# A change to a kernel

A Trainium2 kernel in raw Bass. Each change is traced through the code before it is run; then its result is given, and at the end why.

## The inputs

From the reference program:

~~~python
D_MODEL = 1024
BATCH = 1
SEQ = 1024
DEPTH = 2
DEC_BATCH = 1
DEC_SEQ = 64
PAST_LEN = 256
CHUNK = 64
N_MIXERS = 2
N_LRU_LAYERS = (DEPTH + 1) // 2
N_RWKV_LAYERS = DEPTH // 2
LRU_WIDTH = D_MODEL
LRU_BLOCKS = 8
LRU_BLOCK_DIM = LRU_WIDTH // LRU_BLOCKS
LRU_CONV = 4
LRU_C = 8.0
RWKV_HEAD = 64
RWKV_HEADS = D_MODEL // RWKV_HEAD
DECAY_LORA = 64
AAA_LORA = 64
GATE_LORA = 128
D_FF = 3 * D_MODEL
FFN_CONV = 3
RMS_EPS = 1e-6
GN_EPS = 64e-5
kernel_name = 'hybrid_rglru_rwkv7_convffn_stream_step'
~~~

The reference program's inputs, by name, type and shape:

~~~text
x_prompt: float32 [1, 1024, 1024]
x_sample: float32 [1, 64, 1024]
state_lru_conv: float32 [1, 1, 3, 1024]
state_lru_h: float32 [1, 1, 1024]
state_rwkv_shift: float32 [1, 1, 1024]
state_rwkv_wkv: float32 [1, 1, 16, 64, 64]
state_ffn_conv: float32 [2, 1, 2, 6144]
norm_mix: float32 [2, 1024]
norm_ffn: float32 [2, 1024]
norm_final: float32 [1024]
lru_w_x: float32 [1, 1024, 1024]
lru_b_x: float32 [1, 1024]
lru_w_y: float32 [1, 1024, 1024]
lru_b_y: float32 [1, 1024]
lru_conv_w: float32 [1, 4, 1024]
lru_conv_b: float32 [1, 1024]
lru_ga_w: float32 [1, 8, 128, 128]
lru_ga_b: float32 [1, 8, 128]
lru_gx_w: float32 [1, 8, 128, 128]
lru_gx_b: float32 [1, 8, 128]
lru_lambda: float32 [1, 1024]
lru_w_out: float32 [1, 1024, 1024]
lru_b_out: float32 [1, 1024]
rw_mu: float32 [1, 6, 1024]
rw_w_r: float32 [1, 1024, 1024]
rw_w_k: float32 [1, 1024, 1024]
rw_w_v: float32 [1, 1024, 1024]
rw_w_o: float32 [1, 1024, 1024]
rw_w0: float32 [1, 1024]
rw_w1: float32 [1, 1024, 64]
rw_w2: float32 [1, 64, 1024]
rw_a0: float32 [1, 1024]
rw_a1: float32 [1, 1024, 64]
rw_a2: float32 [1, 64, 1024]
rw_g1: float32 [1, 1024, 128]
rw_g2: float32 [1, 128, 1024]
rw_k_k: float32 [1, 1024]
rw_k_a: float32 [1, 1024]
rw_r_k: float32 [1, 16, 64]
rw_ln_w: float32 [1, 1024]
rw_ln_b: float32 [1, 1024]
ffn_w_up: float32 [2, 1024, 6144]
ffn_conv_w: float32 [2, 3, 6144]
ffn_conv_b: float32 [2, 6144]
ffn_w_down: float32 [2, 3072, 1024]
~~~

## The kernel

This version passes the check below. Parts that the changes do not touch are left out, as marked.

~~~python
from contextlib import ExitStack
import numpy as np
import concourse.bass as bass
from concourse import mybir
ALU = mybir.AluOpType
ACT = mybir.ActivationFunctionType
F32 = mybir.dt.float32
F32R = mybir.dt.float32r
P = 128
D = 1024
KT = D // P
SEQ, DEC = 1024, 64
GAP = 4
SAMPLE = SEQ + GAP
COLS = SAMPLE + DEC
HIST = SAMPLE - 1
CH = 3
CW = COLS // CH
PAD = 4
ROW = PAD + COLS
# ... lines 21 to 43 left out
VEC = ["mix0", "mix1", "ffn0", "ffn1", "final", "b_x", "b_y", "cw0", "cw1", "cw2", "cw3", "cb",
       "ga_b", "gx_b", "lam", "b_out", "h0", "lc0", "lc1", "lc2", "shift",
       "mu0", "mu1", "mu2", "mu3", "mu4", "mu5", "w0", "a0"]
VAT = {name: n * KT for n, name in enumerate(VEC)}
# ... lines 48 to 53 left out
PRIMED = ("dma_fs1", "dma_m1", "dma_m2", "dma_state")
class Tally:
    def __init__(self, eng, sems):
        self.eng, self.sems = eng, sems
        self.n, self.latest, self.turn, self.per = {}, None, None, {}
    def at(self, name, n):
        unit = 16 if name.startswith("dma_") else 1
        n += name in PRIMED
        assert n > 0, name
        per = self.per.get(name, 0) if self.turn is not None else 0
        return self.sems[name], self.turn * (unit * per) + unit * n if per else unit * n
    def next(self, name, k=1):
        self.n[name] = self.n.get(name, 0) + k
        return self.at(name, self.n[name])
    def own(self):
        return self.at(self.latest, self.n[self.latest])
    def made(self, name, n=None):
        self.n[name] = self.n.get(name, 0) + 1 if n is None else n
        self.latest = name
        return self.sems[name], 16 if name.startswith("dma_") else 1
    def enter(self, turn, per):
        self.turn, self.per, self.start = turn, per, dict(self.n)
    def leave(self, turns):
        for k, v in self.n.items():
            got = v - self.start.get(k, 0)
            if k in ("taken0", "taken1"):
                self.n[k] += self.per.get(k, 0) * (turns - 1)
                continue
            assert got in (0, self.per.get(k, 0)), (self.eng, k, got)
            if got:
                self.n[k] = self.start.get(k, 0) + got * turns
        self.turn, self.per = None, {}
FFN_TURN = dict(w_lo=12, w_hi=12, dma_w0=6, dma_w1=6, conv=8, hist=8, kept=8, tap=16, gelu=4, p_full=4, p_hi=4,
                p_lo=4, dma_fp0=1, dma_fp1=1, dma_fs0=1, dma_fs1=1, acc_ready=24, taken0=12, taken1=12)
FFN_TURNS = (STEPS - 2) // 2
MIXES = [0, 2, 3]
M_LRU = 1
M_N1 = M_LRU + 4 * KT + LRU_GROUPS * KT
# ... lines 92 to 98 stand in the diff
H_FINAL = 6 * KT
W_FFN1 = N_LRU
W_PROJ = W_FFN1 + N_FFN
W_OUT = W_PROJ + N_PROJ
W_FFN2 = W_OUT + N_OUT
def groups(b, size):
    a, z = BATCHES[b]
    return [(c, min(c + size, z)) for c in range(a, z, size)]
def build(nc, io):
    ctx = ExitStack()
    with ctx:
        base = -(-nc.sbuf_base // 64) * 64
        def at(name, shape, offset, dt=F32):
            return nc.alloc_sbuf_tensor_at(name, [P] + shape, dt, offset=base + offset)
        x_at = 0
        h_at = x_at + KT * COLS * 4
        l_at = h_at + KT * (COLS + 2) * 4
        p_at = l_at + KT * (COLS + 2) * 4
        t_at = p_at + KT * ROW * 4
        w_at = t_at + 8 * ROW * 4
        c_at = w_at + 24576
        X = at("X", [KT, COLS], x_at)
        HH = at("HH", [KT, COLS], h_at, F32R)
        HL = at("HL", [KT, COLS], l_at, F32R)
        HS = at("HS", [KT, COLS + 2], h_at, F32R)
        HSL = at("HSL", [KT, COLS + 2], l_at, F32R)
        PH = at("PH", [4, COLS], p_at, F32R)
        PL = at("PL", [4, COLS], p_at + 4 * COLS * 4, F32R)
        HF = at("HF", [KT, ROW], p_at)
        T = at("T", [8, ROW], t_at)
        TR = at("TR", [8, ROW], t_at, F32R)
        RAW = [at(f"RAW{s}", [KT, P], w_at + 4096 * s) for s in range(2)]
        WH = [at(f"WH{s}", [KT, P], w_at + 8192 + 8192 * s, F32R) for s in range(2)]
        WL = [at(f"WL{s}", [KT, P], w_at + 12288 + 8192 * s, F32R) for s in range(2)]
        o = c_at
        CO = at("CO", [C_LV], o); o += C_LV * 4
        V = at("V", [NV], o); o += NV * 4
        DV = at("DV", [14, KT], o); o += 14 * KT * 4
        GW = [at(f"GW{s}", [2, P], o + 1024 * s) for s in range(2)]; o += 2048
# ... lines 138 to 142 left out
        SR = at("SR", [ROW], o); o += ROW * 4
# ... lines 144 to 148 left out
        MT = at("MT", [NCH, CHUNK], o); o += PACK * 4
        UV = at("UV", [NCH, HEADS, CHUNK], o); o += NCH * 512
        RA = at("RA", [2, 6, CHUNK], o); o += 2 * BW * 4
        W = at("W", [6, CHUNK], o); o += BW * 4
        RT = at("RT", [6, CHUNK], o); o += BW * 4
        PT = at("PT", [6, CHUNK], o); o += BW * 4
        M = at("M", [6, CHUNK], o); o += BW * 4
        B = at("B", [6, CHUNK], o); o += BW * 4
        NN = at("NN", [2, 6, CHUNK], o); o += 2 * BW * 4
        NI = at("NI", [6, CHUNK], o); o += BW * 4
        assert o <= p_at
        o = p_at
        BK = at("BK", [NCH, 2, CHUNK], o); o += NCH * 512
        Y = at("Y", [NCH, CHUNK], o); o += PACK * 4
        BON = at("BON", [PACK], o); o += PACK * 4
        Z1 = at("Z1", [PACK], o); o += PACK * 4
        Z2 = at("Z2", [NCH, CHUNK + 1], o); o += NCH * (CHUNK + 1) * 4
        assert o <= t_at
        o = t_at
        LW = at("LW", [PACK], o); o += PACK * 4
        AA = at("AA", [PACK], o); o += PACK * 4
        GG = at("GG", [PACK], o); o += PACK * 4
        RR = at("RR", [PACK], o); o += PACK * 4
        KK = at("KK", [PACK], o); o += PACK * 4
        X1 = at("X1", [PACK], o); o += PACK * 4
        X2 = at("X2", [PACK], o); o += PACK * 4
        X3 = at("X3", [PACK], o); o += PACK * 4
        assert o <= w_at
        o = w_at + 8192
        VV = at("VV", [PACK], o); o += PACK * 4
        LV = at("LV", [LEVELS, CHUNK], o); o += LEVELS * CHUNK * 4
        IST = at("IST", [CHUNK], o); o += CHUNK * 4
        SCAN = at("SCAN", [BW], o); o += BW * 4
        Q1 = at("Q1", [PACK], o); o += PACK * 4
        SE = [at(f"SE{s}", [CHUNK], o + 256 * s) for s in range(2)]; o += 512
        SS = [at(f"SS{s}", [CHUNK], o + 256 * s) for s in range(2)]; o += 512
        SIN = at("SIN", [CHUNK], o); o += 256
        assert o <= c_at, (o, c_at)
# ... lines 187 to 198 stand in the diff
            s_mean k_cent k_csq s_var k_gln k_grs k_pn k_pt k_padd k_out""".split()
        sems = {n: ctx.enter_context(nc.semaphore(n)) for n in names}
        def vec(name, k):
            c = VAT[name] + k
            return V[:, c:c + 1]
        ONES, MG = CO[:, 0:P], CO[:, C_MG:C_MG + P]
        HALF = [slice(0, CHUNK), slice(CHUNK, P)]
        scr, scrm = io["scratch"], io["scratch_m"]
        def flat(t):
            return t[:, :, :].rearrange("p n c -> p (n c)")
        def mix_row(i):
            return 2 + i % 4 if i < KT else i % KT % 6
        def row3(t):
            return t.rearrange("p (j c) -> p j c", j=CH)
        def tails(t, keep):
            w = COLS - SEQ
            return t[:, SEQ - w:COLS].rearrange("p (s c) -> p s c", s=2)[:, :, w - keep:w]
        def chunks(t):
            return t.rearrange("p (n c) -> p n c", c=CHUNK)
        def pick(t, turn, plus=0):
            if turn is None:
                return t[plus]
            names = " ".join("abcde"[:len(t.shape) - 2])
            return t[bass.ds(turn + plus, 1)].rearrange(f"o p {names} -> (o p) {names}")
        block = ctx.enter_context(nc.Block())
        @block.sync
        def _(sp):
            t = Tally(sp, sems)
            def weight(n, turn=None):
                s = n % 2
                if n >= 2:
                    sp.wait_ge(*t.at("w_lo", n - 1))
                src = io["weights"][n] if turn is None else pick(io["weights"], turn * 12, n)
                sp.dma_start(RAW[s][:, :, :].rearrange("p k c -> p (k c)"), src).then_inc(*t.made(f"dma_w{s}"))
            for j, name in enumerate(PRIMED):
                sp.dma_start(PRIME[:, j, :], io["consts"][:, 0:2]).then_inc(sems[name], 16)
            sp.dma_start(V[:, :], io["vectors"]).then_inc(*t.made("dma_const"))
            sp.dma_start(CO[:, :], io["consts"][:, 0:C_LV]).then_inc(*t.made("dma_const"))
# ... lines 237 to 240 left out
            for q, tile in enumerate((PP, PQ)):
# ... lines 242 to 251 left out
                    weight(n)
                    n += 1
            def ffn(layer, first, convs):
                def step(s, tiles, turn=None):
                    b = s % 2
                    if s:
                        sp.wait_ge(*t.at("conv", convs + 4 * (s - 1)))
                    src = io["ffn_vec"][layer, s] if turn is None else pick(io["ffn_vec"][layer], turn * 2, s)
                    sp.dma_start(FP[b][:, :, :], src).then_inc(*t.made(f"dma_fp{b}"))
                    if s >= 1:
                        keep(s - 1, turn)
                    for q in tiles:
                        weight(q, turn)
                def keep(s, turn=None):
                    sp.wait_ge(*t.next("kept", 4))
                    dst = io["ffn_state"][layer, s] if turn is None else pick(io["ffn_state"][layer], turn * 2, s)
                    sp.dma_start(dst, FS[s % 2][:, :, :, :]).then_inc(*t.made(f"dma_fs{s % 2}"))
                t.n["kept"] = convs_kept[layer]
                w = first + 2
                step(0, range(w, w + 4))
                w += 4
                with sp.Fori(0, FFN_TURNS) as turn:
                    t.enter(turn, FFN_TURN)
                    step(1, range(w, w + 6), turn)
                    step(2, range(w + 6, w + 12), turn)
                    t.leave(FFN_TURNS)
                w += 12 * FFN_TURNS
                step(STEPS - 1, range(w, w + 6))
                keep(STEPS - 1)
                for q in range(w + 6, w + 8):
                    if q < N_TILES:
                        weight(q)
            convs_kept = [2 * KT, 2 * KT + 2 * FT]
            ffn(0, W_FFN1, KT)
            for q in range(W_PROJ + 2, W_OUT):
                weight(q)
            sp.wait_ge(*t.at("acc_ready", M_OUT))
            sp.wait_ge(*t.at("h_lo", 6 * KT // 2))
# ... lines 290 to 297 stand in the diff
            def load(b, f, tile, j, event):
                a, z = BATCHES[b][0] * CHUNK, BATCHES[b][1] * CHUNK
                src = scr[j][f]
                sp.dma_start(tile[:, a:min(z, SEQ)], src[:, a:min(z, SEQ)]).then_inc(*t.made(event))
                if z > SEQ:
                    sp.dma_start(tile[:, SEQ:z], src[:, SAMPLE:COLS]).then_inc(*t.made(event))
            def interval(job):
                if job + 4 < JOBS:
                    f, b = divmod(job + 4, NB)
                    if job >= -1:
                        sp.wait_ge(*t.at("k_g", 8 * (job + 2)))
                        sp.wait_ge(*t.at("k_bonus", job + 2))
                    for tile, j in ((LW, 0), (KK, 4), (AA, 1), (RR, 3), (VV, 5)):
                        load(b, f, tile, j, f"dma_in{b}")
                if 0 <= job < JOBS:
                    f, b = divmod(job, NB)
                    if job:
                        sp.wait_ge(*t.at(f"dma_m{b}", f))
                    load(b, f, GG, 2, f"dma_pq{b}")
                    if b == NB - 1:
                        sp.dma_start(SIN[:, :], io["wkv"][f]).then_inc(*t.made("dma_sin"))
                if job >= 1:
                    f, b = divmod(job - 1, NB)
                    a, z = BATCHES[b][0] * CHUNK, BATCHES[b][1] * CHUNK
                    sp.wait_ge(*t.next("k_out"))
                    sp.dma_start(scrm[f][:, a:z], GG[:, a:z]).then_inc(*t.made(f"dma_m{b}"))
                    if b == NB - 1:
                        sp.wait_ge(*t.next("k_s", NCH))
                        for q in range(2):
                            dst = io["wkv_out"][q][f]
                            sp.dma_start(dst, SE[q][:, :]).then_inc(*t.made("dma_state"))
            for job in range(-4, JOBS - 2):
                interval(job)
            def result(k):
                b = k % 4
                sp.dma_start(T[:, 4 + b, 0:SEQ], scrm[k][:, 0:SEQ]).then_inc(*t.made(f"dma_load{b}"))
                sp.dma_start(T[:, 4 + b, SAMPLE:COLS], scrm[k][:, SEQ:PACK]).then_inc(*t.made(f"dma_load{b}"))
            interval(JOBS - 2)
            interval(JOBS - 1)
            sp.wait_ge(*t.at("m_clear", 1))
# ... lines 338 to 359 left out
        def _(act):
            t = Tally(act, sems)
            def run(out, in_, func, event, bias=0.0, scale=1.0, n=None):
                if t.latest:
                    act.wait_ge(*t.own())
                act.activation(out, in_, func, bias=bias, scale=scale).then_inc(*t.made(event, n))
            def w_hi(n, ready):
# ... lines 367 to 369 left out
                if ready:
                    act.wait_ge(*t.at("acc_ready", ready))
                run(WH[n % 2][:, :, :], RAW[n % 2][:, :, :], ACT.Copy, "w_hi")
            def evacuate(m, out, func, bias=0.0, scale=1.0):
                act.wait_ge(*t.at("acc_ready", m + 1))
                run(out, ACC[m % 2], func, f"taken{m % 2}", bias, scale, m // 2 + 1)
            def norm(m, source, n=None, weights=None):
                for k in range(KT):
# ... lines 378 to 384 left out
                    run(T[:, 3 if k == 0 else 4 + k % 2, 0:COLS], X[:, k, :], ACT.Square, "squared")
# ... lines 386 to 389 left out
                evacuate(m, row3(T[:, 2, 0:COLS]), ACT.Ln, bias=RMS_EPS, scale=1.0 / D)
                run(T[:, 2, 0:COLS], T[:, 2, 0:COLS], ACT.Exp, "rstd", scale=-0.5)
            def h_hi(k, source="h_full", row=None):
                if source:
                    act.wait_ge(*t.next(source))
                run(HH[:, k, :], T[:, 4 + k % 4 if row is None else row, 0:COLS], ACT.Copy, "h_hi")
            act.wait_ge(*t.at("dma_const", 2))
            lam = V[:, VAT["lam"]:VAT["lam"] + KT]
            run(DV[:, 6, :], lam, ACT.Abs, "absv")
            run(DV[:, 6, :], DV[:, 6, :], ACT.Exp, "absv", scale=-1.0)
            run(DV[:, 7, :], lam, ACT.Relu, "absv", scale=-1.0)
# ... lines 401 to 406 left out
            def gates(m, f):
                evacuate(m, row3(R), ACT.Sigmoid, bias=vec("ga_b", f))
                evacuate(m + 1, row3(I), ACT.Sigmoid, bias=vec("gx_b", f))
                if f == 0:
                    act.wait_ge(*t.next("vprep"))
                run(Q, R, ACT.Tanh, "tan", scale=DV[:, 8, f:f + 1])
                run(R, R, ACT.Exp, "tan", scale=DV[:, 12, f:f + 1])
                if f:
                    act.wait_ge(*t.at("p_lo", f))
                run(S, Q, ACT.Sqrt, "root")
            def p_hi(slot, src):
                act.wait_ge(*t.next("p_full"))
                run(PH[:, slot, :], src, ACT.Copy, "p_hi")
            for g in range(LRU_GROUPS):
# ... lines 421 to 424 left out
                evacuate(m, row3(UB), ACT.Identity, bias=vec("b_x", f))
# ... lines 426 to 429 left out
                evacuate(m + 1, row3(UB), ACT.Identity, bias=vec("b_x", f + 1))
                w_hi(n + 3, m + 2)
                evacuate(m + 2, row3(T[:, 2, 0:COLS]), ACT.Gelu_apprx_tanh, bias=vec("b_y", f))
                w_hi(n + 4, m + 3)
                gates(m + 3, f)
                evacuate(m + 5, row3(T[:, 3, 0:COLS]), ACT.Gelu_apprx_tanh, bias=vec("b_y", f + 1))
# ... lines 436 to 447 left out
            def added(m0):
                return lambda k: act.wait_ge(*t.at(f"taken{(m0 + k) % 2}", (m0 + k) // 2 + 1))
            def ffn(m, n):
                def step(s, m, n):
                    for j in range(2):
# ... lines 453 to 456 left out
                        run(gate, gate, ACT.Gelu_apprx_tanh, "gelu")
# ... lines 458 to 468 left out
                with act.Fori(0, FFN_TURNS) as turn:
                    if t.latest:
                        act.wait_ge(*t.own())
# ... lines 472 to 487 left out
            def added_and_shift(k):
                if k in (1, 3):
                    act.wait_ge(*t.next("mu_w"))
                    run(TR[:, 6 + k // 2, 0:D], T[:, k // 2, 0:D], ACT.Copy, "sh_hi")
# ... lines 492 to 494 left out
            m = M_PROJ
            halves, mixed = 0, 0
            def mix_half():
                nonlocal halves
                if halves < len(MIXES) * KT:
                    j, k = MIXES[halves // KT], halves % KT
                    before = (3 * KT + halves - k) // 2
                    name = "h_lo1" if k % 2 else "h_lo"
                    if halves < KT:
                        if halves >= 4:
                            act.wait_ge(*t.at(name, before + k // 2 - 1))
                    elif k == 0:
                        act.wait_ge(*t.at("h_lo", before))
                        act.wait_ge(*t.at("h_lo1", before))
                    elif k >= 6:
                        act.wait_ge(*t.at(name, before + 1))
                    run(T[:, mix_row(halves), 0:COLS], HF[:, k, PAD:ROW], ACT.Copy, "mixhalf", scale=DV[:, j, k:k + 1])
                    halves += 1
            def mix_hi(m, k):
                nonlocal mixed
                if k < KT - 1:
                    act.wait_ge(*t.next("h_used"))
                else:
                    act.wait_ge(*t.at("acc_ready", m + 1))
                h_hi(k, row=mix_row(mixed))
                mixed += 1
                if mixed <= KT - 4 or (mixed > KT and k in (2, 3)):
                    mix_half()
            for k in range(KT):
                act.wait_ge(*t.at("hf", 2 * k + 3))
                run(HS[:, k, :], HF[:, k, PAD - 2:ROW], ACT.Copy, "h_hi")
            for k in range(4):
                mix_half()
            for k in range(KT - 1):
                mix_hi(None, k)
            lora, lora_g = T[:, 6, 0:COLS], T[:, 7, 0:COLS]
            w_hi(n, m + 1)
            half_acc = lambda h: ACC[m % 2][HALF[h]]
            run(row3(lora)[HALF[0]], half_acc(0), ACT.Tanh, "lora")
            run(row3(lora)[HALF[1]], half_acc(1), ACT.Copy, f"taken{m % 2}", n=m // 2 + 1)
            mix_hi(m + 1, KT - 1)
            evacuate(m + 1, row3(lora_g), ACT.Sigmoid)
            run(TR[:, 0, 0:COLS], lora, ACT.Copy, "lora_hi")
            w_hi(n + 1, m + 2)
            act.wait_ge(*t.at("h_lo", 3 * KT // 2 + 3))
# ... lines 540 to 552 stand in the diff
                act.dma_start(scr[j, f], row).then_inc(*t.made(f"dma_spill{b}"))
                t.latest = f"taken{m % 2}"
                spills += 1
            spill(m, 3, 0, ACT.Copy)
            m += 1
# ... lines 558 to 568 stand in the diff
                spill(m, 2, f, ACT.Copy)
                m += 1
            w_hi(n, m)
            n += 1
            for j in range(3, 6):
                for f in range(j == 3, KT):
                    if f == KT - 1 and j < 5:
                        for k in range(KT):
                            mix_hi(m, k)
                    spill(m, j, f, ACT.Copy)
                    if j < 5 and f - (j == 3) < 6:
                        mix_half()
                    m += 1
                    if j < 5 or f < KT - 2:
# ... lines 583 to 590 stand in the diff
                has_p, has_k = 0 <= job + 2 < JOBS, job + 3 < JOBS
                a, z = BATCHES[job % NB]
                la, lz = BATCHES[(job + 1) % NB]
                pb = (job + 2) % NB
                pa, pz = BATCHES[pb]
                lo, hi = pa * CHUNK, pz * CHUNK
                kf, kb = divmod(job + 3, NB)
                klo, khi = BATCHES[kb][0] * CHUNK, BATCHES[kb][1] * CHUNK
                pf, nf = (job + 2) // NB, (job - 1) // NB
                na, nz = BATCHES[(job - 1) % NB]
                q1 = Q1[:, na * CHUNK:nz * CHUNK]
                q, inv = job + 2, job + 1
                def bank(n, chunks_, half=slice(0, P)):
                    return PS[half, n, 0:chunks_ * CHUNK].rearrange("p (n c) -> p n c", c=CHUNK)
                def turned(k):
                    if has_l:
                        act.wait_ge(*t.at("k_mb", MB_ALL * inv + (4 * k if k < LEVELS - 1 else MB_ALL)))
                        run(MT[:, la:lz, :], bank(5, lz - la), ACT.Copy, "k_mtc")
                def scaled_key():
                    if has_k:
                        act.wait_ge(*t.next(f"dma_in{kb}", 10 if kb == NB - 1 else 5))
                        run(X1[:, klo:khi], KK[:, klo:khi], ACT.Copy, "k_kk", scale=PP[:, kf, 0:1])
                def key_square():
                    if has_k:
                        run(X2[:, klo:khi], X1[:, klo:khi], ACT.Square, "k_sq")
                def spread_out():
                    if has_s:
                        act.wait_ge(*t.next("k_ra", 4))
                        run(RA[:, :, 0:z - a, :].rearrange("p s n c -> p s (n c)"), PS[:, 3:5, 0:(z - a) * CHUNK], ACT.Copy, "k_rae")
                def norm_ln():
                    if has_k:
                        act.wait_ge(*t.next("k_max"))
                        run(X2[:, klo:khi], X2[:, klo:khi], ACT.Ln, "k_ln", scale=float(2 ** LNS))
                def norm_exp():
                    if has_k:
                        run(X2[:, klo:khi], X2[:, klo:khi], ACT.Exp, "k_rn", scale=-0.5, bias=0.5 * LNS * float(np.log(2.0)))
                def solved_values():
                    if has_s:
                        act.wait_ge(*t.at("k_wv", 2 * job + 2))
                        for h in range(HEADS):
                            run(UV[HALF[h], a:z, h, :], bank(4, z - a, HALF[h]), ACT.Copy, "k_sae")
                def solved_keys():
                    if has_s:
                        act.wait_ge(*t.at("k_w", 2 * job + 2))
                        run(W[:, 0:z - a, :], bank(3, z - a), ACT.Copy, "k_we")
                def decay_in():
                    if has_p:
                        act.wait_ge(*t.next("k_scan"))
                        run(Z2[:, pa:pz, 1:], chunks(Z1[:, lo:hi]), ACT.Exp, "k_ez2", scale=-DECAY)
                def growth():
                    if has_p:
                        run(Z1[:, lo:hi], Z1[:, lo:hi], ACT.Exp, "k_ez1", scale=DECAY)
                def key_factor():
                    if has_p:
                        run(X3[:, lo:hi], AA[:, lo:hi], ACT.Identity, "k_ka", scale=PP[:, pf, 1:2], bias=PP[:, pf, 3:4])
                def centred_square():
                    if has_n:
                        act.wait_ge(*t.next("k_cent"))
                        run(q1, flat(Y)[:, na * CHUNK:nz * CHUNK], ACT.Square, "k_csq")
                def affine():
                    if has_n:
                        y = flat(Y)[:, na * CHUNK:nz * CHUNK]
                        act.wait_ge(*t.next("k_pn"))
                        run(y, y, ACT.Identity, "k_pt", scale=PQ[:, nf, 0:1], bias=PQ[:, nf, 1:2])
                def values():
                    if has_p:
                        act.wait_ge(*t.next("k_tv", 2))
                        for h in range(HEADS):
                            run(UV[HALF[1 - h], pa:pz, h, :], bank(3, pz - pa, HALF[1 - h]), ACT.Copy, "k_vt")
                def group_ln():
                    if has_n:
                        act.wait_ge(*t.next("s_var", 2))
                        run(q1, PS[:, 2, 0:(nz - na) * CHUNK], ACT.Ln, "k_gln", scale=1.0 / CHUNK, bias=GN_EPS)
                def group_exp():
                    if has_n:
                        run(q1, q1, ACT.Exp, "k_grs", scale=-0.5)
                def keys():
                    if has_p:
                        act.wait_ge(*t.next("k_tb", 4))
                        run(G[:, pa:pz, :, 2 * CHUNK:].rearrange("p n h c -> p h n c"),
                            PS[:, 3:5, 0:(pz - pa) * CHUNK].rearrange("p h (n c) -> p h n c", c=CHUNK), ACT.Copy, "k_bkt")
                def outputs_y():
                    if has_s:
                        act.wait_ge(*t.next("k_y", 2))
                        run(Y[:, a:z, :], bank(1, z - a), ACT.Copy, "k_ys")
# ... lines 676 to 699 left out
            w_hi(W_OUT, M_OUT)
            for k in range(KT):
                if k == 4:
                    act.wait_ge(*t.at("k_out", JOBS))
                    act.wait_ge(*t.at("dma_state", 2 * KT))
                    w_hi(W_OUT + 1, M_OUT)
                act.wait_ge(*t.next(f"dma_load{k % 4}", 2))
                h_hi(k, None)
            m, n = M_OUT + KT, W_OUT + 2
# ... lines 709 to 715 left out
        def _(pool):
            t = Tally(pool, sems)
            def rest(out, full, hi, wait, event):
                pool.wait_ge(*t.next(wait))
                if t.latest:
                    pool.wait_ge(*t.own())
                pool.tensor_tensor(out, full, hi, ALU.subtract).then_inc(*t.made(event))
            n = 0
            def w_lo(k=1):
                nonlocal n
                for _ in range(k):
                    if n < N_TILES:
                        s = n % 2
                        rest(WL[s][:, :, :], RAW[s][:, :, :], WH[s][:, :, :], "w_hi", "w_lo")
# ... lines 730 to 752 left out
            def ffn():
# ... lines 754 to 759 left out
                with pool.Fori(0, FFN_TURNS) as turn:
                    if t.latest:
                        pool.wait_ge(*t.own())
# ... lines 763 to 777 left out
            for q, parts in ((0, ((1, 0, CHUNK), (4, CHUNK, P))), (1, ((5, 0, P),))):
                pool.wait_ge(*t.at(f"dma_w{q}", W_PROJ // 2 + 1))
                for j, a, z in parts:
                    mu = V[:, VAT[f"mu{j}"]:VAT[f"mu{j}"] + KT].unsqueeze(2).to_broadcast([P, KT, z - a])
                    if t.latest:
                        pool.wait_ge(*t.own())
                    pool.tensor_tensor(by_mu(T[:, q, 0:D])[:, :, a:z], RAW[q][:, :, a:z], mu, ALU.mult).then_inc(*t.made("mu_part"))
                pool.wait_ge(*t.own())
                pool.tensor_tensor(RAW[q][:, :, :], RAW[q][:, :, :], by_mu(T[:, q, 0:D]), ALU.subtract).then_inc(*t.made("mu_w"))
            for q in range(2):
                rest(TR[:, q, 0:D], T[:, q, 0:D], TR[:, 6 + q, 0:D], "sh_hi", "sh_lo")
# ... lines 789 to 797 left out
            rest(TR[:, 1, 0:COLS], T[:, 6, 0:COLS], TR[:, 0, 0:COLS], "lora_hi", "lora_lo")
            w_lo()
            rest(TR[:, 3, 0:COLS], T[:, 7, 0:COLS], TR[:, 2, 0:COLS], "lora_hi", "lora_lo")
# ... lines 801 to 809 left out
            def tt(out, x, y, op, event):
                if t.latest:
                    pool.wait_ge(*t.own())
# ... lines 813 to 869 left out
            t.latest = None
# ... lines 871 to 880 left out
        def _(pe):
            t = Tally(pe, sems)
            def split_product(m, blocks, last=None):
                acc = ACC[m % 2]
                if m >= 2:
                    pe.wait_ge(*t.at(f"taken{m % 2}", m // 2))
                for i, (wh, wl, xh, xl, before, after) in enumerate(blocks):
                    if before:
                        before()
                    for q, (a, b) in enumerate(((wh, xh), (wh, xl), (wl, xh))):
                        for j in range(CH):
                            mm = pe.matmul(acc[:, j, :], a, b[:, j * CW:(j + 1) * CW],
                                           start=(i == 0 and q == 0), stop=(i == len(blocks) - 1 and q == 2))
                    if after:
                        mm.then_inc(*t.made(after))
                mm.then_inc(*t.made("acc_ready"))
            def up(m, n, fresh=False, release=False):
                s = n % 2
                pe.wait_ge(*t.next("w_lo"))
                split_product(m, [(WH[s][:, k, :], WL[s][:, k, :], HH[:, k, :], HL[:, k, :],
                                   (lambda k=k: pe.wait_ge(*t.next("h_lo1" if k % 2 else "h_lo"))) if fresh else None,
                                   "h_used" if release and k < KT - 1 else None) for k in range(KT)])
            def down(m, n, s):
                pe.wait_ge(*t.next("p_lo", 2))
                for d in range(KT):
# ... lines 906 to 908 left out
                    split_product(m + d, [(WH[w][:, 2 * (d % 4) + k, :], WL[w][:, 2 * (d % 4) + k, :],
# ... lines 910 to 912 left out
            def norm(m):
                pe.wait_ge(*t.next("summed", KT - 1))
                if m >= 2:
                    pe.wait_ge(*t.at(f"taken{m % 2}", m // 2))
                for j in range(CH):
                    mm = pe.matmul(ACC[m % 2][:, j, :], ONES, T[:, 3, j * CW:(j + 1) * CW], start=True, stop=True)
                mm.then_inc(*t.made("acc_ready"))
# ... lines 920 to 922 left out
            U = [T[:, 1, 0:COLS], SR[:, 0:COLS]]
            def gates(m, f):
                pe.wait_ge(*t.next("conv"))
                pe.wait_ge(*t.next(f"dma_gw{f % 2}"))
                for q in range(2):
                    if m + q >= 2:
                        pe.wait_ge(*t.at(f"taken{(m + q) % 2}", (m + q) // 2))
                    for j in range(CH):
                        mm = pe.matmul(ACC[(m + q) % 2][:, j, :], GW[f % 2][:, q, :], U[f % 2][:, j * CW:(j + 1) * CW],
                                       start=True, stop=True)
                    mm.then_inc(*t.made("acc_ready"))
# ... lines 934 to 944 left out
            m += 1
            def ffn(m, n):
                def step(m, n, fresh=False):
                    for q in range(4):
                        up(m + q, n + q, fresh=fresh and q == 0)
                    return m + 4, n + 4
                m, n = step(m, n, fresh=True)
                for s in range(1, STEPS - 1):
                    m, n = step(m, n)
                    m, n = down(m, n, s - 1)
                m, n = step(m, n)
                m, n = down(m, n, STEPS - 2)
                return down(m, n, STEPS - 1)
            m, n = ffn(m, n)
            norm(m)
            m += 1
            for q in range(2):
                pe.wait_ge(*t.next("w_lo"))
                pe.wait_ge(*t.next("sh_lo"))
                pe.wait_ge(*t.at(f"taken{(m + q) % 2}", (m + q) // 2))
            for k in range(KT):
                pe.wait_ge(*t.next("h_lo1" if k % 2 else "h_lo"))
                for q in range(2):
                    acc = ACC[(m + q) % 2]
                    s, sh, sl = (n + q) % 2, TR[:, 6 + q, k * P:(k + 1) * P], TR[:, q, k * P:(k + 1) * P]
                    for i, (w, x, c) in enumerate(((WH[s][:, k, :], HS, 2), (WH[s][:, k, :], HSL, 2), (WL[s][:, k, :], HS, 2),
                                                   (sh, HS, 1), (sh, HSL, 1), (sl, HS, 1))):
                        for j in range(CH):
                            mm = pe.matmul(acc[:, j, :], w, x[:, k, j * CW + c:(j + 1) * CW + c],
                                           start=(k == 0 and i == 0), stop=(k == KT - 1 and i == 5))
                    if k == KT - 1:
                        mm.then_inc(*t.made("acc_ready"))
                if k < KT - 1:
                    mm.then_inc(*t.made("h_used"))
            m, n = m + 2, n + 2
            up(m, n, fresh=True)
            m, n = m + 1, n + 1
# ... lines 982 to 998 stand in the diff
            pe.wait_ge(*t.next("lora_lo"))
            for f in range(KT):
                split_product(m, [(WH[s][:, f, :], WL[s][:, f, :], TR[:, 2, 0:COLS], TR[:, 3, 0:COLS], None, None)])
                m += 1
            n += 1
            for j in range(3):
                for f in range(j == 0, KT):
                    up(m, n, fresh=(f == 0), release=(j < 2 and f == KT - 1))
                    m, n = m + 1, n + 1
            assert (m, n) == (M_OUT, W_OUT)
            pe.wait_ge(*t.at("dma_const2", 3))
            pe.wait_ge(*t.at("taken0", (M_OUT + 1) // 2))
            pe.wait_ge(*t.at("taken1", M_OUT // 2))
            bank2 = None
            def interval(job):
                has_s, has_l, has_n = 0 <= job < JOBS, 0 <= job + 1 < JOBS, job >= 1
                has_p, has_k = 0 <= job + 2 < JOBS, job + 3 < JOBS
                f, b = divmod(job, NB)
                a, z = BATCHES[b]
                la, lz = BATCHES[(job + 1) % NB]
                pb = (job + 2) % NB
                pa, pz = BATCHES[pb]
                ka, kz = BATCHES[(job + 3) % NB]
                na, nz = BATCHES[(job - 1) % NB]
                q = job + 2
                inv = job + 1
                lm, mc = LEVELS - 2, LEVELS - 2
                def held(*counts):
                    for name, count in counts:
                        if count:
                            pe.wait_ge(*t.at(name, count))
                def mul(out, lhsT, rhs, event=None, first=True):
                    mm = pe.matmul(out, lhsT, rhs, start=first, stop=True, skip_group_check=True)
                    if event:
                        mm.then_inc(*t.made(event))
                def tile(bank, h, i, w=CHUNK):
                    return PS[HALF[h], bank, i * w:(i + 1) * w]
                def sums(src, event, reader, count):
# ... lines 1037 to 1039 left out
                    bank2 = (reader, count)
# ... lines 1041 to 1245 left out
        def _(dve):
            t = Tally(dve, sems)
            def tt(out, a, b, op, event, n=None):
                if t.latest:
                    dve.wait_ge(*t.own())
                dve.tensor_tensor(out, a, b, op).then_inc(*t.made(event, n))
            def ts(out, a, s1, s2, op1, op2, event):
                if t.latest:
                    dve.wait_ge(*t.own())
                dve.tensor_scalar(out, a, s1, s2, op1, op2).then_inc(*t.made(event))
            def stt(out, a, s, b, op1, op2, event, n=None):
                if t.latest:
                    dve.wait_ge(*t.own())
                dve.scalar_tensor_tensor(out=out, in0=a, scalar=s, in1=b, op0=op1, op1=op2).then_inc(*t.made(event, n))
            def copy(out, a, event):
                if t.latest:
                    dve.wait_ge(*t.own())
                dve.tensor_copy(out, a).then_inc(*t.made(event))
            def fill(out, value, event):
                if t.latest:
                    dve.wait_ge(*t.own())
# ... lines 1267 to 1274 left out
            def h_rows(name, at, event="h_full"):
                dve.wait_ge(*t.next("rstd"))
                for k in range(KT):
# ... lines 1278 to 1287 left out
                    stt(out, X[:, k, :], vec(name, k), T[:, 2, 0:COLS], ALU.mult, ALU.mult, event)
# ... lines 1289 to 1292 left out
            def conv(src, out, taps, bias, between=None):
                last = len(taps) - 1
                ts(out, src[:, PAD:ROW], taps[last], bias, ALU.mult, ALU.add, "tap")
# ... lines 1296 to 1300 left out
            def take(m, d, bias=None):
                dve.wait_ge(*t.at("acc_ready", m + 1))
                x = row3(X[:, d, :])
                if bias is None:
                    tt(x, ACC[m % 2], x, ALU.add, f"taken{m % 2}", m // 2 + 1)
                else:
                    stt(x, ACC[m % 2], bias, x, ALU.add, ALU.add, f"taken{m % 2}", m // 2 + 1)
            def take_all(m, last, bias=False, first=0):
                for d in range(first, KT):
                    take(m + d, d, vec("b_out", d) if bias else None)
# ... lines 1311 to 1320 left out
            if t.latest:
                dve.wait_ge(*t.own())
# ... lines 1323 to 1335 left out
            UB, U = T[:, 0, :], [T[:, 1, 0:COLS], SR[:, 0:COLS]]
            R, I, S, Q = (T[:, r, 0:COLS] for r in (4, 5, 6, 7))
            def lru_conv(m, f):
                dve.wait_ge(*t.at(f"taken{m % 2}", m // 2 + 1))
                for j in range(3):
                    copy(UB[:, PAD + HIST - 2 + j:PAD + HIST - 1 + j], vec(f"lc{j}", f), "hist")
                copy(ST[:, f, 0:6].rearrange("p (s c) -> p s c", s=2), tails(UB[:, PAD:], 3), "kept")
                conv(UB, U[f % 2], [vec(f"cw{j}", f) for j in range(4)], vec("cb", f))
            def drive(m, f):
                dve.wait_ge(*t.at(f"taken{(m + 1) % 2}", (m + 1) // 2 + 1))
# ... lines 1346 to 1350 left out
            def run_on(f):
                fill(R[:, HIST:SAMPLE], 0.0, "post")
                copy(S[:, HIST:SAMPLE], vec("h0", f), "post")
                if t.latest:
                    dve.wait_ge(*t.own())
# ... lines 1356 to 1360 left out
            for g in range(LRU_GROUPS):
# ... lines 1362 to 1374 left out
                else:
                    for d in range(KT):
                        take(m + d, d, vec("b_out", d) if g == 1 else None)
# ... lines 1378 to 1385 left out
            def ffn(m, stored):
                def step(s, m):
# ... lines 1388 to 1391 left out
                    for j in range(2):
                        gate, val = T[:, 2 + 2 * j, 0:COLS], T[:, 3 + 2 * j, 0:COLS]
                        dve.wait_ge(*t.at("p_lo", t.n.get("p_full", 0) - 1))
                        for q, out in ((0, gate), (1, val)):
                            v = FP[b][:, 2 * j + q, :]
                            ub = T[:, q, :]
                            dve.wait_ge(*t.at(f"taken{m % 2}", m // 2 + 1))
# ... lines 1399 to 1409 left out
                with dve.Fori(0, FFN_TURNS) as turn:
                    if t.latest:
                        dve.wait_ge(*t.own())
# ... lines 1413 to 1431 left out
            for k in range(KT):
                stt(HF[:, k, PAD:ROW], X[:, k, :], vec("mix1", k), T[:, 2, 0:COLS], ALU.mult, ALU.mult, "hf")
                copy(HF[:, k, PAD + HIST:PAD + SAMPLE], vec("shift", k), "hf")
# ... lines 1435 to 1439 left out
            for i, (j, k) in enumerate((j, k) for j in MIXES for k in range(KT)):
                dve.wait_ge(*t.next("mixhalf"))
                tmp = T[:, mix_row(i), 0:COLS]
                stt(tmp, HF[:, k, PAD - 1:ROW - 1], vec(f"mu{j}", k), tmp, ALU.mult, ALU.add, "h_full")
# ... lines 1444 to 1455 left out
            def interval(job):
# ... lines 1457 to 1470 left out
                def bank(n, count):
                    return PS[:, n, 0:count * CHUNK].rearrange("p (n c) -> p n c", c=CHUNK)
                def wide(x, count):
                    return x.unsqueeze(1).to_broadcast([P, count, CHUNK])
# ... lines 1475 to 1495 left out
                def scan():
                    if has_p:
                        dve.wait_ge(*t.next(f"dma_in{pb}", 10 if pb == NB - 1 else 5))
                        if t.latest:
                            dve.wait_ge(*t.own())
# ... lines 1501 to 1583 left out
            fill(T[:, 4:8, SEQ:SAMPLE], 0.0, "m_clear")
# ... lines 1585 to 1591 left out
            m = M_OUT
# ... lines 1593 to 1601 left out
def blocks(w, rows, cols):
    return np.stack([w[r * P:(r + 1) * P, c * P:(c + 1) * P] for r, c in zip(rows, cols)], 1)
# ... lines 1604 to 1614 left out
    upto, before = s[:, None] <= s[None, :], s[:, None] < s[None, :]
# ... lines 1616 to 1627 left out
def layout(a):
# ... lines 1629 to 1647 left out
    lora = np.concatenate([f("rw_w1")[0], f("rw_a1")[0]], 1)
    tiles += [up_tile(lora, 0), up_tile(f("rw_g1")[0], 0), up_tile(f("rw_w_r")[0], 0)]
# ... lines 1650 to 1657 left out
    vecs = dict(mix0=f("norm_mix")[0], mix1=f("norm_mix")[1], ffn0=f("norm_ffn")[0], ffn1=f("norm_ffn")[1],
                final=f("norm_final"), b_x=f("lru_b_x")[0], b_y=f("lru_b_y")[0], cb=f("lru_conv_b")[0],
                ga_b=f("lru_ga_b")[0], gx_b=f("lru_gx_b")[0], lam=f("lru_lambda")[0], b_out=f("lru_b_out")[0],
                h0=f("state_lru_h")[0, 0], shift=f("state_rwkv_shift")[0, 0], w0=f("rw_w0")[0], a0=f("rw_a0")[0])
# ... lines 1662 to 1685 left out
def kernel(**inputs):
# ... lines 1687 to 1690 left out
    io = {k: nc.dram_tensor(k, list(s), F32, kind="ExternalInput").ap() for k, s in INPUTS.items()}
    io |= {k: nc.dram_tensor(k, list(s), F32, kind="ExternalOutput").ap() for k, s in OUTPUTS.items()}
    io["scratch"] = nc.dram_tensor("scratch", [6, KT, P, COLS], F32, kind="Internal").ap()
    io["scratch_m"] = nc.dram_tensor("scratch_m", [KT, P, PACK], F32, kind="Internal").ap()
    build(nc, io)
    return outputs(run_bass_kernel_spmd(nc, [arrays], core_ids=[0]).results[0])
~~~

## The check

Each version is built for the chip and then run in the instruction-level simulator with its race detector on. The run must end, and the outputs must be finite and agree with the reference within bounds. A version can fail by a data race, a semaphore race, a deadlock, NaN or inf, wrong values, a read of memory that it has not written, or a refusal by the build. The simulator fills memory that was never written with NaN and refuses most reads of bytes that still belong to an earlier tile.

## Change 1, to the kernel above

~~~diff
--- before.py
+++ after.py
@@ -92,7 +92,8 @@
 M_FFN1 = M_N1 + 1
 M_N2 = M_FFN1 + 2 * FT + STEPS * KT
 M_PROJ = M_N2 + 1
-M_OUT = M_PROJ + 2 + 6 * KT
+M_OUT = M_PROJ + 2 + 4 * KT
+SPILLS = [11, 11, 10]
 M_N3 = M_OUT + KT
 M_FFN2 = M_N3 + 1
 M_N4 = M_FFN2 + 2 * FT + STEPS * KT
@@ -187,12 +188,12 @@
         PS = ctx.enter_context(nc.psum_tensor("PS", [P, 8, 512], F32))
         ACC = [PS[:, 0:3, 0:CW], PS[:, 3:6, 0:CW]]
         names = """dma_w0 dma_w1 dma_const dma_x0 dma_x1 dma_x2 dma_x3 dma_x4 dma_x5 dma_x6 dma_x7 dma_gw0 dma_gw1 dma_fp0 dma_fp1 dma_fs0 dma_fs1
-            dma_spill0 dma_spill1 dma_spill2 dma_in0 dma_in1 dma_in2 dma_pq0 dma_pq1 dma_pq2 dma_pair dma_sin dma_const2 dma_state
+            dma_spill0 dma_spill1 dma_spill2 dma_lr0 dma_lr1 dma_lr2 dma_lr3 dma_lr4 dma_in0 dma_in1 dma_in2 dma_pq0 dma_pq1 dma_pq2 dma_pair dma_sin dma_const2 dma_state
             dma_m0 dma_m1 dma_m2 dma_load0 dma_load1 dma_load2 dma_load3
             dma_y0 dma_y1 dma_st
             w_hi w_lo acc_ready taken0 taken1 pads vprep absv hist kept tap conv gelu squared summed rstd
             h_full h_hi h_lo h_lo1 h_used mixhalf hf p_full p_hi p_lo tan root post
-            lora lora_hi lora_lo mu_w sh_hi sh_lo mu_part m_clear
+            lora lora_hi lora_lo lr_ready lr_taken mu_w sh_hi sh_lo mu_part m_clear
             k_kk k_sq s_kk k_max k_ln k_rn k_scan k_ones k_ez2 k_ez1 k_arr k_ar k_ka k_k2 k_prep k_kn k_bk1 k_b k_bk
             s_bon k_bonus k_tv k_vt k_g k_gm k_tb k_bkt k_l0 k_nm k_nti k_nsq k_bx k_lm k_bm k_mb k_mc k_mtc k_om
             k_ra k_rae k_w k_wv k_we k_sae k_rp k_rt k_pp k_q k_ch k_s k_y k_ys
@@ -290,8 +291,8 @@
             sp.wait_ge(*t.at("h_lo1", 6 * KT // 2))
             weight(W_OUT)
             weight(W_OUT + 1)
-            for name in ("dma_spill0", "dma_spill1", "dma_spill2"):
-                sp.wait_ge(*t.at(name, 2 * KT))
+            for b, count in enumerate(SPILLS):
+                sp.wait_ge(*t.at(f"dma_spill{b}", count))
             for tile, a, b in ((LV[:, :, :].rearrange("p l c -> p (l c)"), C_LV, C_IST),
                                (IST[:, :], C_IST, C_SCAN), (SCAN[:, :], C_SCAN, C_END)):
                 sp.dma_start(tile, io["consts"][:, a:b]).then_inc(*t.made("dma_const2"))
@@ -540,13 +541,13 @@
             act.wait_ge(*t.at("h_lo1", 3 * KT // 2 + 3))
             run(TR[:, 2, 0:COLS], lora_g, ACT.Copy, "lora_hi")
             m, n = m + 2, n + 2
-            spills = 2
+            spills = 0
             def spill(m, j, f, func, bias=0.0):
                 nonlocal spills
                 b = spills % 3
                 row = SR[:, 0:COLS] if b == 2 else T[:, 6 + b, 0:COLS]
-                if spills >= 5:
-                    act.wait_ge(*t.at(f"dma_spill{b}", (spills - 2) // 3))
+                if spills >= 3:
+                    act.wait_ge(*t.at(f"dma_spill{b}", spills // 3))
                 evacuate(m, row3(row), func, bias=bias)
                 if t.latest:
                     act.wait_ge(*t.own())
@@ -558,11 +559,23 @@
             w_hi(n, m)
             n += 1
             act.wait_ge(*t.at("lora_lo", 2))
+            rows = [T[:, r, 0:COLS] for r in (4, 5, 7)] + [SR[:, 0:COLS], T[:, 6, 0:COLS]]
+            act.wait_ge(*t.at("dma_spill0", 1))
             for f in range(KT):
-                act.wait_ge(*t.at("acc_ready", m + 2))
-                spill(m, 0, f, ACT.Sigmoid, vec("w0", f))
-                spill(m + 1, 1, f, ACT.Sigmoid, vec("a0", f))
-                m += 2
+                for q in range(2):
+                    if 2 * f + q >= 5:
+                        act.wait_ge(*t.at(f"dma_lr{(2 * f + q) % 5}", (2 * f + q) // 5))
+                for j in range(CH):
+                    for q in range(2):
+                        act.wait_ge(*t.at("lr_ready", 2 * (CH * f + j) + q + 1))
+                        run(rows[(2 * f + q) % 5][:, j * CW:(j + 1) * CW], ACC[(m + q) % 2][:, j, :], ACT.Sigmoid, "lr_taken",
+                            bias=vec(("w0", "a0")[q], f))
+                for q in range(2):
+                    act.wait_ge(*t.own())
+                    act.dma_start(scr[q, f], rows[(2 * f + q) % 5]).then_inc(*t.made(f"dma_lr{(2 * f + q) % 5}"))
+                    t.latest = "lr_taken"
+            for r in range(5):
+                act.wait_ge(*t.at(f"dma_lr{r}", 4 if r == 0 else 3))
             w_hi(n, m)
             n += 1
             for f in range(KT):
@@ -583,8 +596,8 @@
                         w_hi(n, m)
                         n += 1
             assert m == M_OUT
-            for b in range(3):
-                act.wait_ge(*t.at(f"dma_spill{b}", 2 * KT))
+            for b, count in enumerate(SPILLS):
+                act.wait_ge(*t.at(f"dma_spill{b}", count))
             act.wait_ge(*t.at("k_om", 1))
             def interval(job):
                 has_s, has_l, has_n = 0 <= job < JOBS, 0 <= job + 1 < JOBS, job >= 1
@@ -982,17 +995,19 @@
             s = n % 2
             pe.wait_ge(*t.next("w_lo"))
             pe.wait_ge(*t.next("lora_lo"))
+            for q in range(2):
+                pe.wait_ge(*t.at(f"taken{(m + q) % 2}", (m + q) // 2))
             for f in range(KT):
-                for q in range(2):
-                    pe.wait_ge(*t.at(f"taken{(m + q) % 2}", (m + q) // 2))
-                for i, (w, r) in enumerate(((WH[s], 0), (WH[s], 1), (WL[s], 0))):
-                    for j in range(CH):
+                for j in range(CH):
+                    if f:
+                        pe.wait_ge(*t.at("lr_taken", 2 * (CH * (f - 1) + j + 1)))
+                    for i, (w, r) in enumerate(((WH[s], 0), (WH[s], 1), (WL[s], 0))):
                         for q in range(2):
                             mm = pe.matmul(ACC[(m + q) % 2][:, j, :], w[HALF[q], f, :], TR[HALF[q], r, j * CW:(j + 1) * CW],
                                            start=(i == 0), stop=(i == 2))
-                            if i == 2 and j == CH - 1:
-                                mm.then_inc(*t.made("acc_ready"))
-                m += 2
+                            if i == 2:
+                                mm.then_inc(*t.made("lr_ready"))
+            pe.wait_ge(*t.at("lr_taken", 2 * CH * KT))
             n += 1
             s = n % 2
             pe.wait_ge(*t.next("w_lo"))
~~~

### Trace

1. Hunks in order.
- Constants: M_OUT drops by 16 groups; SPILLS = [11, 11, 10] is new.
- Semaphores: dma_lr0..4, lr_ready and lr_taken are added.
- SP: the dma_spill waits use SPILLS.
- ACT spill: the counter starts at 0 instead of 2, so the first row and the reuse wait change.
- ACT decay and a-gate stage: 16 spills become per-bank evacuations into T rows 4, 5, 7, SR and T row 6, with dma_lr stores.
- ACT end: the waits use SPILLS.
- PE: the same 16 products, bank by bank, counted by lr_ready and gated by lr_taken.

2. Group count. Remaining groups are 2 (lora) + 1 (r, f=0) + 8 (gate) + 7 + 8 + 8 = 34 = 2 + 4*KT. M_OUT falls by an even 16, so every `m % 2` keeps its ACC. PE's `assert (m, n) == (M_OUT, W_OUT)` and ACT's `assert m == M_OUT` both hold. `taken` still gets one increment per m, because the sixteen products no longer use it.

3. Spill counts. Calls are 1 + 8 + 23 = 32, numbered 0..31. Row 0 takes 0, 3..30, which is 11; row 1 takes 1..31, which is 11; row 2 takes 2..29, which is 10. SPILLS agrees. Call 3 waits dma_spill0 for 3//3 = 1, call 30 for 10. These are the right previous stores.

4. PE and ACT handshake. PE raises lr_ready in order f, j, q. At f=0, j=0 it reaches 1, 2; at f=3, j=1 it is 21, 22; the last is 48. ACT waits `2 * (CH * f + j) + q + 1`: 1, 2; 21, 22; 47, 48. They match. PE at f=1, j=0 waits lr_taken 2, and at f=7, j=2 waits 2*(18+2+1) = 42, which is ACT's count after f=6, j=2. The closing wait is 48. No cycle: ACT at f needs PE at f, and PE at f needs ACT at f-1.

5. Do PE and ACT meet in a PSUM bank? ACC[0] is banks 0..2 and ACC[1] banks 3..5. PE writes banks j and 3+j for f only after both were read for f-1, while ACT reads other banks. The skill's PSUM page makes a collision a matter of the same bank and quadrant; the lr_taken wait keeps them apart. Each q has its own bank, so `start=(i == 0)` clears no other open group.

6. First PE use of the two accumulators. With m = M_PROJ+3, PE waits taken for M_PROJ+1 and M_PROJ+2. That covers lora_g and r0. After the loop, `split_product(m, ...)` checks the same taken counts, and the lr_taken 48 wait covers the last sigmoids.

7. Row reuse in the new stage. Index 2f+q runs 0..15 over 5 rows. Index 5 waits dma_lr0 for 1, index 10 for 2, index 15 for 3. Totals are 4 for row 0 and 3 for the others, as the closing loop waits. Each slot has its own semaphore with one store in flight. `t.latest = "lr_taken"` and the own wait put every store after the last sigmoid.

8. Are T rows 4 and 5 free? Mix 0 uses rows 2 + i % 4, so k=6 and k=7 sit there. PE's fresh r0 product waits for all eight h_lo/h_lo1 counts, and ACT has consumed r0's acc_ready. Halves 8 onward start only in the later spill loop, after all dma_lr waits. T row 7 holds lora_g, which Pool reads; `act.wait_ge(*t.at("lora_lo", 2))` precedes its new write. T row 6 is guarded by dma_spill0 at 1. SR was already written hereabouts by the old first spill.

9. Weight slot after the stage: `w_hi(n, m)` now asks acc_ready only for r0. Does it overwrite WH while lr matmuls read it? ACT has already waited lr_ready 48, the last of those matmuls, and the skill's TensorE page says MATMULs start and complete in program order. Closed.

10. DRAM: SP reads scr[0] and scr[1] without a dma_lr wait. ACT waited every dma_lr before the gate spills, and SP waits for the final dma_spill counts, so the stores are ordered through ACT.

11. The first spill: `spill(m, 3, 0, ACT.Copy)` stands before the `lora_lo` 2 wait. Formerly spills=2 gave b=2 and SR. Now b=0 and the row is `T[:, 6, 0:COLS]`, which is `lora`. Pool reads that row in `rest(TR[:, 1, 0:COLS], T[:, 6, 0:COLS], TR[:, 0, 0:COLS], "lora_hi", "lora_lo")`. What makes Pool finish before ACT's evacuation writes row 6?

12. ACT's waits before that write include acc_ready for r0, its own previous instruction, and h_lo/h_lo1 at 3*KT//2+3. ACT's lora_hi only lets Pool start. `spills >= 3` is false, so no store wait applies either. Another path is through PE: r0 waits w_lo for tile W_PROJ+2 and the mix-0 h_lo counts. PE's lora_lo wait comes after r0, with the lr stage.

13. Could r0's w_lo come after Pool's lora subtract? Pool has one `w_lo()` between the two lora subtracts. ACT issues `w_hi(n, m + 1)` for tile W_PROJ+2 ahead of the lora evacuation, then lora_hi, then `w_hi(n + 1, m + 2)` for W_PROJ+3, then the second lora_hi. Pool's printed sequence lora, w_lo, lora_g mirrors lora_hi, w_hi(n+1), lora_hi. PE also consumes the W_PROJ+3 w_lo beside the first lora_lo. On that reading W_PROJ+2 was split earlier and r0 needs nothing after the lora subtract. Pool's lines 789 to 797, which would settle the count, are left out.

14. Consequence: ACT may overwrite row 6 with r0 while Pool still reads lora from it. The old start on SR, with rows 6 and 7 taken only after the lora_lo wait, avoided this. The printed lines show no edge that replaces it.

15. Weighing: counts, banks, slots and DRAM order close. The unordered pair is Pool's read of T row 6 against ACT's first spill into it. A race detector would report it whatever the timing, and wrong values would come only as a later effect. The forecast is a data race, with doubt left by the omitted Pool lines.

Verdict before the run: it fails with a data race (chance of passing: 29 in 100).

### Result

The version failed with a data race.

~~~text
RaceCondition: Single-core race (core 0)
WRITE(T_57) without proper synchronization with prior op READ(T_57) which is Pool instruction #160, but this WRITE is only synchronized with Pool instructions through #159.
Prior Instruction I-4831 :  PL TensorTensor wait:S[w_lo]>=99 out=[dt.float32r@TR_58_set+1096:[[8768, 128], [1, 1092]]] in=[dt.float32@T_57_set+6576:[[8768, 128], [1, 1092]], dt.float32r@TR_58_set:[[8768, 128], [1, 1092]]] op=AluOpType.subtract  update:S[lora_lo]++1
Current Instruction I-1901 : ACT Activation wait:S[lora_hi]>=2 out=[dt.float32@T_57_set+6576:[[8768, 128], [1, 1092]]] in=[dt.float32@PS_set+1536:[[4096, 128], [512, 3], [1, 364]], 0, 1, 0] func=ActivationFunctionType.Copy  update:S[taken1]++1
~~~

## Trying a fix

Steps 11 to 14 found it: ACT I-1901, the first spill, writes `T[:, 6, 0:COLS]` while Pool I-4831 (#160) reads `lora`; ACT is ordered only through #159. The spill needs `lora_lo` at 1, which I-4831 raises, before it; this keeps the new row order and SPILLS.

~~~diff
--- before.py
+++ after.py
@@ -555,4 +555,5 @@
                 t.latest = f"taken{m % 2}"
                 spills += 1
+            act.wait_ge(*t.at("lora_lo", 1))
             spill(m, 3, 0, ACT.Copy)
             m += 1
~~~

I-4831 raises `lora_lo` itself, so the wait orders its read before the write. Its wait for `w_lo` 99 likely means tile W_PROJ + 2, whose `w_hi` ACT issued earlier, and the first `lora_hi` is out too, so no cycle is visible. Row 7 and the later use of row 6 stay behind `lora_lo` 2 and `dma_spill0` 1. Left-out readers of the old spill counts, or a second race in the sigmoid rows, remain the doubt. Chance of passing: 85 in 100.

The patched version passed the check.

The run confirms that one wait for `lora_lo` 1 before the r0 spill ends the race without a cycle, and that no second fault shows in the simulator; the patched version was not run on a chip. It cures the fault. It gives up the overlap of r0's evacuation with Pool's first lora subtract. Another place to mend is `spills = 0`, with the counts that hang on it. Reading `w_lo` 99 as tile W_PROJ + 2 rested on left-out lines.

## Why change 1 failed

The deciding rule is the message's: a write needs an order after the earlier read on another engine. Before the change the first spill went to SR, and no spill wrote row 6 or 7 until ACT had waited for `lora_lo` 2.

A chip is exposed too: engines run in parallel, and the Trainium skill's architecture page calls unsynchronised access to the same memory a real hazard.

The trace in hindsight. The forecast was right, and by the real cause; steps 11 and 12 decided it, and they hold.

The recounts hold too: 34 groups; 11, 11 and 10 spills; lr_ready 48; a last PE gate inside the loop of 42 and a closing one of 48; 4 stores in the first lr row and 3 in each other. The patched version keeps all of them and passes.

Step 13 rested on the left-out Pool lines, guessing that r0 needs nothing Pool does after the lora subtract. The message bears this out: ACT's order through Pool ends one instruction before the subtract. That instruction was a weight split: `rest` waits for Pool's own latest instruction, and I-4831 waits for `w_lo` 99.

To carry over. When a change shifts the start of a rotating row counter, recompute the row of every early use and check that every earlier access to that row, on any engine, is ordered before the first write.
